# A change to a kernel

A Trainium2 kernel in Tile. Each change is traced through the code before it is run; then its result is given, and at the end why.

## The inputs

From the reference program:

~~~python
D_MODEL = 2048
BATCH = 1
SEQ = 512
DEPTH = 1
N_MIXERS = 4
PLE_DIM = 256
EPS = 1e-6
BLOCK = 128
SWA_HEADS = 32
SWA_KV_HEADS = 4
SWA_HEAD_DIM = 64
SWA_GROUP = SWA_HEADS // SWA_KV_HEADS
SWA_WIDTH = SWA_HEADS * SWA_HEAD_DIM
SWA_KV_WIDTH = SWA_KV_HEADS * SWA_HEAD_DIM
WINDOW = 128
REL_BUCKETS = 32
REL_MAX_DIST = 128
CONV_WIDTH = D_MODEL
CONV_TAPS = 3
SSM_WIDTH = D_MODEL
SSM_GROUP = 16
SSM_STATE = 64
SSM_GROUPS = SSM_WIDTH // SSM_GROUP
DT_MIN = 1e-3
DT_MAX = 1e-1
FOX_HEADS = 32
FOX_HEAD_DIM = 64
FOX_WIDTH = FOX_HEADS * FOX_HEAD_DIM
kernel_name = 'hybrid_swa_conv_s5_fox_trunk'
~~~

The reference program's inputs, by name, type and shape:

~~~text
x: float32 [1, 512, 2048]
p: float32 [1, 1, 512, 256]
norm_g: float32 [1, 2048]
final_g: float32 [2048]
rel_bias: float32 [32, 32]
swa_w_in: float32 [1, 2048, 4608]
swa_w_out: float32 [1, 2048, 2048]
swa_sinks: float32 [1, 32]
conv_w_in: float32 [0, 2048, 8192]
conv_kernel: float32 [0, 3, 2048]
conv_w_out: float32 [0, 2048, 2048]
ssm_w_in: float32 [0, 2048, 4096]
ssm_lam_re: float32 [0, 128, 64]
ssm_lam_im: float32 [0, 128, 64]
ssm_log_dt: float32 [0, 128]
ssm_b_re: float32 [0, 128, 64, 16]
ssm_b_im: float32 [0, 128, 64, 16]
ssm_c_re: float32 [0, 128, 16, 64]
ssm_c_im: float32 [0, 128, 16, 64]
ssm_d: float32 [0, 2048]
ssm_w_glu: float32 [0, 2048, 4096]
ssm_b_glu: float32 [0, 4096]
ssm_w_out: float32 [0, 2048, 2048]
fox_w_in: float32 [0, 2048, 8192]
fox_w_fg: float32 [0, 2048, 32]
fox_b_fg: float32 [0, 32]
fox_w_out: float32 [0, 2048, 2048]
ple_proj: float32 [1, 256, 2048]
ple_norm: float32 [1, 2048]
ple_gate: float32 [1, 2048, 2048]
~~~

## The kernel

This version passes the check below. Parts that the changes do not touch are left out, as marked.

~~~python
from contextlib import ExitStack
from functools import partial as partial_of
import numpy as np
import concourse.bass as bass
import concourse.tile as tile
from concourse import mybir
from concourse.masks import make_identity
from concourse._compat import with_exitstack
F32 = mybir.dt.float32
F32R = mybir.dt.float32r
AF = mybir.ActivationFunctionType
ALU = mybir.AluOpType
AX = mybir.AxisListType
PSUM = bass.MemoryType.PSUM
D = 2048
S = 512
P = 128
KC = D // P
NB = S // P
HEADS = 32
KVH = 4
HD = 64
PAIRS = HEADS // 2
TWOS = PAIRS // 2
HB = P // 2
UNITS = S // HB
QB = P // 4
KEYS = P + QB
BUCKETS = 32
MAX_DIST = 128
WINDOW = 128
PLE = 256
EPS = 1e-6
MASKED = -3.0e38
TOEP = 384
WARM = 37
PAD = 48
def bucket_of(dist):
    exact = BUCKETS // 2
    d = np.maximum(dist, 1).astype(np.float32)
    large = exact + (
        np.log(d / exact) / np.log(MAX_DIST / exact) * (BUCKETS - exact)
    ).astype(np.int32)
    large = np.minimum(large, BUCKETS - 1)
    return np.where(dist < exact, dist, large).astype(np.int32)
@with_exitstack
def trunk_kernel(ctx: ExitStack, tc: tile.TileContext, a: dict):
    nc = tc.nc
    def pool(name, bufs=1, **kw):
        return ctx.enter_context(tc.tile_pool(name=name, bufs=bufs, **kw))
    ctx.enter_context(tc.manual_schedule(engines={mybir.EngineType.PE, mybir.EngineType.SP}))
# ... lines 52 to 54 left out
    others = {"s": banks_s.enter_context(tc.tile_pool(name="psum_s", bufs=2, space=PSUM))}
    const.tile([P, PAD], F32, name="pad")
    pn = const.tile([P, KC], F32, name="pn")
    whole = pool("whole", bufs=4)
    wpool = pool("wpool", bufs=3)
    acts = pool("acts", bufs=KC // 2)
    mid = ExitStack()
    more = mid.enter_context(tc.tile_pool(name="more", bufs=KC // 2))
    def quarter(name):
        return whole.tile([P, 4, S], F32, tag="quarter", name=name)
    def bank(name, tag):
        return others.get(tag, psum).tile([P, 512], F32, tag=tag, name=name)
    WE = 1024
    class Weights:
        def __init__(self, ahead):
            self.srcs, self.ahead, self.raw, self.made = [], ahead, [], []
        def add(self, src):
            self.srcs.append(src)
        def load(self, upto):
            for i in range(len(self.raw), upto):
                self.raw.append(wpool.tile([P, WE], F32, tag="wraw", name=f"wraw{i}"))
                nc.sync.dma_start(self.raw[i], self.srcs[i])
        def _make(self, i):
            self.load(i + 1)
            raw = self.raw[i]
            hi = wpool.tile([P, WE], F32R, tag="whi", name=f"whi{i}")
            lo = wpool.tile([P, WE], F32R, tag="wlo", name=f"wlo{i}")
            nc.scalar.copy(hi, raw)
            nc.vector.tensor_sub(lo, raw, hi.bitcast(F32))
            self.made.append(tuple(t.rearrange("p (k c) -> p k c", k=8) for t in (hi, lo)))
        def get(self, i):
            while len(self.made) <= min(i + self.ahead, len(self.srcs) - 1):
                self._make(len(self.made))
            return self.made[i]
    W = Weights(ahead=2)
    def mm3(ps, sh, sl, mh, ml, first, last, more=False):
        nc.tensor.matmul(ps, sh, mh, start=first, stop=False, skip_group_check=more)
        nc.tensor.matmul(ps, sh, ml, start=False, stop=False, skip_group_check=more)
        nc.tensor.matmul(ps, sl, mh, start=False, stop=last, skip_group_check=more)
    sinkb = const.tile([P, TWOS], F32, name="sinkb")
    ident = const.tile([P, P], F32, name="ident")
    make_identity(nc, ident)
    warm = const.tile([P, 1], F32, name="warm")
    nc.vector.memset(warm, 1.0)
    nc.scalar.activation(warm, warm, AF.Sqrt)
    ones = nc.const_aps.tensor(1.0, [P, P], mybir.dt.bfloat16)
    warm_ps = bank("warm_ps", "p")
    for _ in range(WARM):
        nc.tensor.matmul(warm_ps[:, :P], ones, ones, start=True, stop=True)
    xh, xl = [], []
    q_ps = {t: bank(f"qps{t}", "p") for t in range(2)}
    kt_ps = [bank(f"ktps{t}", "s") for t in range(2)]
    v_ps = [bank(f"vps{t}", "ttoo"[t]) for t in range(NB)]
    rstd1 = const.tile([P, NB], F32, name="rstd1")
    ssq1 = const.tile([P, NB], F32, name="ssq1")
    def run(gen):
        for _ in gen:
            pass
    def rsqrt_mean(out, ssq, n, nm):
        w = out.shape[-1]
        ms = const.tile([P, w], F32, name=f"ms_{nm}")
        rt = const.tile([P, w], F32, name=f"rt_{nm}")
        y = const.tile([P, w], F32, name=f"y_{nm}")
        t = const.tile([P, w], F32, name=f"t_{nm}")
        nc.vector.tensor_scalar(ms, ssq, 1.0 / n, EPS, op0=ALU.mult, op1=ALU.add)
        nc.scalar.activation(rt, ms, AF.Sqrt)
        yield
        nc.vector.reciprocal(y, rt)
        nc.vector.tensor_mul(t, y, y)
        nc.vector.tensor_mul(t, t, ms)
        nc.vector.tensor_scalar(t, t, -0.5, 1.5, op0=ALU.mult, op1=ALU.add)
        nc.vector.tensor_mul(out, y, t)
    q_at = {int(0.5 + 3.516 * (c // 2)) - 2 + c % 2: c for c in range(2, PAIRS)}
    kinds, g = [], 0
    for m in range(2 * PAIRS - 2):
        if m in q_at:
            kinds.append(("q", q_at[m]))
        else:
            kinds.append(("g", g))
            g += 1
    for kind, c in kinds:
        for n in range(2):
            W.add(a["w_gate_in" if kind == "g" else "w_q"][c][:, n * WE : (n + 1) * WE])
    kvq = mid.enter_context(tc.tile_pool(name="kvq", bufs=1))
    rb = kvq.tile([P, S], F32, name="rb")
    pre = ExitStack()
    start_pool = pre.enter_context(tc.tile_pool(name="start", bufs=3))
    for k in range(KC):
        both = start_pool.tile([P, 2, 768], F32R, tag="w0s", name=f"w0s{k}")
        wh, wl = both[:, 0], both[:, 1]
        xg = start_pool.tile([P, S + 1], F32, tag="xr", name=f"xr{k}")
        nc.sync.dma_start(xg, a["xT"][k * P : (k + 1) * P, :])
        xr, g1 = xg[:, :S], xg[:, S:]
        w0 = start_pool.tile([P, 768], F32, tag="w0", name=f"w0_{k}")
# ... lines 149 to 152 left out
        h = room.tile([P, S], F32R, tag="ah", name=f"xh{k}")
        l = room.tile([P, S], F32R, tag="al", name=f"xl{k}")
# ... lines 155 to 192 left out
        if k == 9:
            run(rsqrt_mean(rstd1, ssq1, D, "r1"))
            rdram = tc.dram_tile([NB, P], F32, name="rdram")
            nc.gpsimd.dma_start(rdram.rearrange("t p -> p t"), rstd1)
            nc.gpsimd.dma_start(rb, rdram.rearrange("t p -> (t p)").partition_broadcast(P))
        if k == 10:
            for h in range(4):
                nc.sync.dma_start(sinkb[QB * h : QB * h + QB], a["sinks"][h].partition_broadcast(QB))
            nc.sync.dma_start(pn, a["ple_norm"])
    W.load(3)
    W.get(0)
    Q = {}
    def evac_q(c, ps):
        d, u = divmod(c, 2)
        if u == 0:
            Q[d] = kvq.tile([P, S // QB, 4, QB], F32R, tag="q", name=f"q{d}", bufs=2)
        nc.vector.scalar_tensor_tensor(out=ps, in0=ps, scalar=HD ** -0.5, in1=rb, op0=ALU.mult, op1=ALU.mult)
        halves = slice(0, 64), slice(64, 128)
        for e in range(2):
            src = ps[halves[e]].rearrange("p (s q) -> p s q", q=QB)
            hi, lo = Q[d][halves[e], :, 2 * u + e], Q[d][halves[1 - e], :, 2 * u + e]
            nc.scalar.copy(hi, src)
            nc.vector.tensor_sub(lo, src, hi.bitcast(F32))
    seam = ExitStack()
    seam.enter_context(
        tc.manual_schedule(engines={getattr(mybir.EngineType, v) for v in ("PE", "SP", "DVE", "Activation")})
    )
    for c in range(2):
        evac_q(c, q_ps[c])
    kt = [kvq.tile([P, S], F32, name=f"kt{t}") for t in range(2)]
    K = {}
    def make_key(h):
        t, e = divmod(h, 2)
        k = K[h] = kvq.tile([P, 2, S], F32R, tag="k", name=f"k{h}", bufs=2)
        same = slice(64 * e, 64 * e + 64)
        for o in (slice(0, 64), slice(64, 128)):
            nc.scalar.copy(k[o, 0], kt[t][same])
        for o in (slice(0, 64), slice(64, 128)):
            nc.vector.tensor_sub(k[o, 1], kt[t][same], k[same, 0].bitcast(F32))
    heads = lambda v: v.rearrange("p (h d) -> p h d", h=KVH)
    V = [kvq.tile([P, KVH, 2, HD], F32R, name=f"V{t}") for t in range(NB)]
    def split(dst, v):
        nc.scalar.copy(dst[:, :, 0, :], heads(v))
        nc.vector.tensor_sub(dst[:, :, 1, :], heads(v), dst[:, :, 0, :].bitcast(F32))
    nc.vector.tensor_mul(kt[0], kt_ps[0], rb)
    make_key(0)
    nc.vector.tensor_mul(kt[1], kt_ps[1], rb)
    full = quarter("values").rearrange("p k (t c) -> p (k t) c", t=2)
    values = [full[:, t] for t in range(NB)]
    for t in range(NB):
        nc.vector.tensor_scalar_mul(values[t], v_ps[t][:, :256], rstd1[:, t : t + 1])
        nc.vector.scalar_tensor_tensor(
            out=values[t], in0=v_ps[t][:, 256:], scalar=rstd1[:, t : t + 1], in1=values[t], op0=ALU.mult, op1=ALU.add
        )
    split(V[0], values[0])
    seam.close()
    misc = quarter("misc")
    relb, tvec = misc[:HEADS, 1, :BUCKETS], misc[:HEADS, 2, :TOEP]
    nc.gpsimd.dma_start(relb, a["rel"])
    nc.gpsimd.memset(tvec, MASKED)
    exact = BUCKETS // 2
    bk = bucket_of(np.arange(WINDOW))
    nc.gpsimd.tensor_copy(tvec[:, P - 1 : P - 1 + exact], relb[:, :exact])
    for b in range(exact, BUCKETS):
        d = np.nonzero(bk == b)[0]
        if len(d):
            lo, n = P - 1 + int(d.min()), len(d)
            nc.gpsimd.tensor_copy(tvec[:, lo : lo + n], relb[:, b : b + 1].to_broadcast([HEADS, n]))
    tdram = tc.dram_tile([HEADS, TOEP], F32, name="tdram")
    nc.gpsimd.dma_start(tdram, tvec)
    pre.close()
    banks_s.close()
    spsum = mid.enter_context(tc.tile_pool(name="psum_w", bufs=1, space=PSUM))
    apool = mid.enter_context(tc.tile_pool(name="attn", bufs=1, reuse_waits="tile"))
    U, T, PT, O, gates, biases = {}, {}, {}, {}, {}, {}
    DV = apool.tile([P, NB - 1, 2, KVH * 2 * HD], F32R, name="DV")
    apool.tile([P, 8], F32, name="pad2")
    diffs = {}
    def make_diff(n):
        if n == 1:
            diffs["all"] = quarter("diffs").rearrange("p k t -> p (k t)")
        w = KVH * HD
        v = values[0] if n == 3 else diffs["all"][:, 3 * S + (n - 1) * w : 3 * S + n * w]
        lower, upper = slice(0, HB), slice(HB, P)
        nc.gpsimd.tensor_sub(v[lower], values[n][lower], values[n - 1][lower])
        nc.gpsimd.tensor_sub(v[upper], values[n - 1][upper], values[n][upper])
        dst = diffs["all"][:, (n - 1) * S : n * S].bitcast(F32R)
        split(dst.rearrange("p (h l d) -> p h l d", h=KVH, l=2), v)
    def spread_diff(n):
        src = diffs["all"][:, (n - 1) * S : n * S]
        for b in range(2):
            for o in range(2):
                nc.sync.dma_start(DV[HB * o : HB * o + HB, n - 1, b].bitcast(F32), src[HB * b : HB * b + HB])
    def first_chores(i):
        if i == 0:
            for n in range(1, NB):
                make_diff(n)
        if 1 <= i < NB:
            split(V[i], values[i])
            spread_diff(i)
    def load_bias(d):
        biases[d] = apool.tile([P, KEYS], F32, tag="bias", name=f"bias{d}", bufs=2)
        for h in range(4):
            src = bass.AP(
                tensor=tdram.tensor, offset=tdram.offset + (4 * d + h) * TOEP + P - QB, ap=[[1, QB], [1, KEYS]]
            )
            nc.sync.dma_start(biases[d][QB * h : QB * h + QB], src)
    def scores(i):
        d, g = divmod(i, UNITS)
        if g == 4 and d + 1 < TWOS:
            load_bias(d + 1)
        key = K[d // 2]
        s_ps = spsum.tile([P, 2, S], F32, tag="w", name=f"s{i}")
        number = [min(2 * g + u + 1, 5) * QB for u in range(2)]
        for u in range(2):
            first, n = max(2 * g + u - 4, 0) * QB, number[u]
            st = Q[d][:, 2 * g + u].rearrange("p h q -> p (h q)")
            nc.tensor.matmul(s_ps[:, u, : 2 * n], st, key[:, :, first : first + n], start=True, stop=True)
        W = KEYS + 2
        t = apool.tile([P, 2, W], F32, tag="t", name=f"t{i}", bufs=3)
        at = t[:, 0, 0:1]
        def two(of, stride, n):
            return bass.AP(tensor=at.tensor, offset=at.offset + of, ap=[at.ap[0], [stride, 2], [1, n]])
        late = QB if g >= 2 else 0
        seen = [t[:, 0, 0 : P + 1], t[:, 1, 1 + late : P + 2 + late] if late else t[:, 1, 0 : P + 1]]
        both = two(0, W + 1 + late if late else W, P + 1)
        pr = [t[:, u, 1 + late * u : 1 + late * u + P] for u in range(2)]
        nc.gpsimd.tensor_copy(two(0, W + W - 1 if late else W, 1), sinkb[:, d : d + 1].unsqueeze(1).to_broadcast([P, 2, 1]))
        bias = biases[d][:, ::-1]
        if g < 2:
            for u, n in enumerate(number):
                if n < P:
                    nc.gpsimd.memset(t[:, u, 1 + n : 1 + P], MASKED)
                nc.vector.tensor_add(t[:, u, 1 : 1 + n], s_ps[:, u, :n], bias[:, KEYS - n :])
            for u, n in enumerate(number):
                nc.vector.tensor_add(t[:, u, 1 : 1 + n], s_ps[:, u, n : 2 * n], t[:, u, 1 : 1 + n])
        else:
            x = t[:, :, 1 : 1 + KEYS]
            nc.vector.tensor_add(x, s_ps[:, :, :KEYS], bias.unsqueeze(1).to_broadcast([P, 2, KEYS]))
            nc.vector.tensor_add(x, s_ps[:, :, KEYS : 2 * KEYS], x)
            nc.vector.tensor_max(two(1, W + P, QB), t[:, :, 1 : 1 + QB], t[:, :, 1 + P : 1 + KEYS])
        sm = apool.tile([P, 24], F32, tag="sm", name=f"sm{i}", bufs=4)
        nc.vector.tensor_reduce(sm[:, 0:2], both, axis=AX.X, op=ALU.max, negate=True)
        for u in range(2):
            su = seen[u]
            nc.scalar.activation(su, su, AF.Exp, bias=sm[:, u : u + 1], accum_out=sm[:, 2 + u : 3 + u])
        nc.vector.reciprocal(sm[:, 4:6], sm[:, 2:4])
        T[i] = apool.tile([P, 2, P], F32, tag="pr", name=f"pr{i}", bufs=3)
        for u in range(2):
            out, src = T[i][:, u], pr[u]
            if late and (g + u) % 2:
                out = out.rearrange("p (h k) -> p h k", h=2)[:, ::-1]
                src = src.rearrange("p (h k) -> p h k", h=2)
            nc.scalar.mul(out, src, sm[:, 4 + u : 5 + u])
    def turn(i):
        d, g = divmod(i, UNITS)
        pr = T.pop(i)
        pt = bank(f"pt{i}", "t")[:, :256]
        for u in range(2):
            nc.tensor.transpose(pt[:, u * P : (u + 1) * P], pr[:, u, :], ident)
        r = apool.tile([P, 2, 256], F32R, tag="r", name=f"r{i}", bufs=2)
        rh, rl = (r[:, l].rearrange("p (h u q) -> p u h q", h=4, u=2) for l in range(2))
        src = pt.rearrange("p (u h q) -> p u h q", u=2, h=4)
        nc.scalar.copy(rh, src)
        nc.vector.tensor_sub(rl, src, rh.bitcast(F32))
        own = None
        if g >= 2:
            own = apool.tile([P, 2, 256], F32R, tag="own", name=f"own{i}", bufs=2)
            rows = slice(0, P) if g % 2 else slice(0, HB)
            flat = lambda v: v[rows].rearrange("p l (u q) -> p (l u) q", q=HB)
            sign = -1 if g % 2 else 1
            nc.gpsimd.affine_select(
                out=flat(own), in_=flat(r).bitcast(F32), pattern=[[0, 8], [sign, HB]], compare_op=ALU.is_ge, fill=0.0,
                base=-HB - 1 if g % 2 else 0, channel_multiplier=-sign,
            )
            here, there = slice(HB, P), slice(0, HB)
            if g % 2 == 0:
                here, there = there, here
            nc.scalar.copy(own[there, 0], own[here, 1].bitcast(F32))
        PT[i] = (r, own)
    def weigh(i):
        d, g = divmod(i, UNITS)
        n, b = divmod(g, 2)
        kv = d // 2
        r, own = PT.pop(i)
        if g == 0:
            U[d] = apool.tile([P, 2, S], F32, tag="u", name=f"u{d}", bufs=3)
        if b == 0:
            O[d] = bank(f"o{i}", "o").rearrange("p (b u e q) -> p b u e q", b=2, u=2, e=2)
        ops = O[d]
        out = ops[:, b].rearrange("p u e q -> p (u e q)")
        first = V[0 if n == 0 else n - 1 + b][:, kv]
        for low in range(2):
            nc.tensor.matmul(out, first, r[:, low], start=low == 0, stop=own is None and low == 1)
        if own is not None:
            nc.tensor.matmul(
                out, DV[:, n - 1, b, kv * 2 * HD : (kv + 1) * 2 * HD], own[:, 0], start=False, stop=True
            )
        if b:
            tmp = apool.tile([P, 2, 2, HB], F32, tag="tmp", name=f"tmp{i}", bufs=1)
            dst = U[d][:, :, n * P : (n + 1) * P].rearrange("p u (b q) -> p b u q", b=2)
            for e, (o, x) in enumerate(((slice(0, 64), slice(64, 128)), (slice(64, 128), slice(0, 64)))):
                nc.scalar.copy(tmp[o], ops[x, :, :, e, :])
                nc.vector.tensor_add(dst[o], ops[o, :, :, e, :], tmp[o])
        if g == UNITS - 1:
            for c in (2 * d, 2 * d + 1):
                weighed.add(c)
                if c in open_gates:
                    due.append(c)
    weighed, open_gates, due = set(), set(), []
    ah, al = {}, {}
    def gate_value():
        c = due.pop(0)
        src = gates[c // 4][:, c % 4, :]
        nc.vector.scalar_tensor_tensor(
            out=src, in0=src, scalar=0.5, in1=U[c // 2][:, c % 2], op0=ALU.mult, op1=ALU.mult
        )
    def open_gate(c, ps):
        x = gates[c // 4][:, c % 4, :]
        nc.vector.tensor_mul(x, ps, rb)
        nc.scalar.activation(ps, x, AF.Tanh, scale=0.5)
        nc.vector.scalar_tensor_tensor(out=x, in0=ps, scalar=1.0, in1=x, op0=ALU.add, op1=ALU.mult)
        open_gates.add(c)
        if c in weighed:
            due.append(c)
    def blk(t):
        return slice(t * P, (t + 1) * P)
    rooms = []
    ORDER_OUT, ORDER_PLE = (1, 7, 2, 6, 5, 3, 4), (2, 7, 1, 6, 5, 3, 4)
    summed, copies, adds = {}, [], []
    def block(nm, r, c, jj, m):
        return a[nm][2 * (c - 1) + jj, 4 * (r - 1) + m]
    SUMS = [("w_out", 7), ("w_out", 5), ("w_out", 6), ("ple_gate", 7), ("ple_gate", 5)]
    for nm, p in SUMS:
# ... lines 427 to 432 left out
    SUM_STEPS = 2 * len(copies) + 6
    def sum_weights(i):
        if i % 2 == 0 and i // 2 < len(copies):
            nc.sync.dma_start(*copies[i // 2])
        elif i % 2 == 1 and 0 <= i // 2 - 3 < len(adds):
            nc.gpsimd.dma_start(*adds[i // 2 - 3], accum_op=ALU.add, max_dma_last_dim=8192)
    class Pieces:
        def __init__(self):
            self.specs, self.base, self.made, self.grown, self.due = [], {}, {}, {}, []
        def add(self, kind, srcs, key=None):
            self.specs.append((kind, srcs, key))
        def _prepare(self, i):
            kind, src, key = self.specs[i]
            if kind == "grow":
                t = self.grown[key]
                nc.gpsimd.dma_start(t, src, accum_op=ALU.add)
            else:
                if kind == "seed":
                    t = self.grown[key] = rooms[0].tile([P, WE], F32, tag="grown", name=f"grown{i}", bufs=8)
                else:
                    t = wpool.tile([P, WE], F32, tag="wraw", name=f"braw{i}")
                nc.sync.dma_start(t.rearrange("p (k c) -> p k c", k=2) if kind == "proj" else t, src)
            self.base[i] = t
        def _split(self, i):
            raw = self.base.pop(i)
            hi = wpool.tile([P, WE], F32R, tag="whi", name=f"bhi{i}")
            lo = wpool.tile([P, WE], F32R, tag="wlo", name=f"blo{i}")
            nc.scalar.copy(hi, raw)
            nc.vector.tensor_sub(lo, raw, hi.bitcast(F32))
            self.made[i] = tuple([t[:, :512], t[:, 512:]] for t in (hi, lo))
        def split_last(self, k, hi, lo):
            i = len(self.specs) - 8 + k
            raw = self.base.pop(i)
            nc.scalar.copy(hi, raw)
            nc.vector.tensor_sub(lo, raw, hi.bitcast(F32))
            self.made[i] = tuple([t[:, :512], t[:, 512:]] for t in (hi, lo))
        done = 0
        def ahead(self, i):
            last = len(self.specs) - 9
            for n in range(max(i, 0), min(i + 6, last) + 1):
                kind = self.specs[n][0]
                if n not in self.base and n >= self.done and kind != "grow" and (kind == "seed" or n <= i + 3):
                    self._prepare(n)
            while self.done <= min(i + 2, last):
                self._split(self.done)
                self.done += 1
        def get(self, i):
            self.ahead(i)
            key = self.specs[i][2]
            if key is not None:
                n = next((n for n in range(i + 1, len(self.specs)) if self.specs[n][2] == key), None)
                if n is not None:
                    self.due.append((i + 6, n))
            while self.due and self.due[0][0] <= i:
                self._prepare(self.due.pop(0)[1])
            return self.made.pop(i)
    B = Pieces()
    def add_stage(nm, order):
        at = {}
        def add_embeds(p, jj):
            if nm == "ple_gate" and p in (1, 5, 3, 4):
                j = jj + 2 * (p in (5, 3))
                B.add("proj", a["ple_proj"].rearrange("(k p) d -> p k d", p=P)[:, :, j * 512 : (j + 1) * 512])
# ... lines 496 to 515 left out
    class Forms:
        def __init__(self, quarters, nm):
            self.q, self.nm, self.made = quarters, nm, {}
        def steps(self, p):
            self.made[p] = []
            for h in range(2):
                a11, a21 = self.q[h][:, :, :256], self.q[h][:, :, 256:]
                a12, a22 = self.q[2 + h][:, :, :256], self.q[2 + h][:, :, 256:]
                if self.nm == "o":
                    src, sub = {
                        1: (a11, None), 7: (a11, (a21, a11)), 2: (a12, None), 6: (a11, (a22, a11)),
                        5: (a21, (a21, a22)), 3: (a12, (a12, a11)), 4: (a22, None),
                    }[p]
                else:
                    src, sub = {
                        2: (a12, None), 7: (a21, (a21, a11)), 1: (a11, None), 6: (a21, (a22, a21)),
                        5: (a11, (a11, a21)), 3: (a12, (a12, a21)), 4: (a22, None),
                    }[p]
                if sub:
                    nc.vector.tensor_sub(src, *sub)
                    yield
                for n in range(2):
                    v = src[:, 2 * n : 2 * n + 2]
                    fh = acts.tile([P, 2, 256], F32R, tag="ah", name=f"fh{self.nm}{p}_{h}{n}")
                    fl = acts.tile([P, 2, 256], F32R, tag="al", name=f"fl{self.nm}{p}_{h}{n}")
                    if p == 1:
                        nc.scalar.mul(fh, v, -1.0)
                        nc.vector.scalar_tensor_tensor(
                            out=fl, in0=v, scalar=-1.0, in1=fh.bitcast(F32), op0=ALU.mult, op1=ALU.subtract
                        )
                    else:
                        nc.scalar.copy(fh, v)
                        nc.vector.tensor_sub(fl, v, fh.bitcast(F32))
                    self.made[p].append((fh, fl))
                    yield
    out_forms = Forms(gates, "o")
    first_form = out_forms.steps(1)
    def projections():
        for m, (kind, c) in enumerate(kinds):
            ps = bank(f"{kind}ps{c}", "p")
            for k in range(KC):
                if m == len(kinds) - 1 and k % 8 == 0:
                    B.ahead(k // 8 - 2)
                if m == len(kinds) - 1 and 2 <= k:
                    next(first_form, None)
                wh, wl = W.get(2 * m + k // 8)
                mm3(ps, wh[:, k % 8, :], wl[:, k % 8, :], xh[k], xl[k], k == 0, k == KC - 1)
                if k == KC - 1:
                    if kind == "q":
                        evac_q(c, ps)
                    else:
                        g = c // 4
                        if c % 4 == 0:
                            gates[g] = quarter(f"gate{g}")
                        open_gate(c, ps)
                yield
    proj = projections()
    during = ExitStack()
    during.enter_context(
        tc.manual_schedule(engines={getattr(mybir.EngineType, v) for v in ("PE", "SP", "Pool")})
    )
    load_bias(0)
    for _ in range(KC):
        next(proj)
    blocks = TWOS * UNITS
    left = KC * (len(kinds) - 1)
    for i in range(blocks + 3):
        if 2 <= i < blocks + 2:
            turn(i - 2)
        if 3 <= i:
            weigh(i - 3)
        if i < blocks:
            scores(i)
            first_chores(i)
            if i in (6, 20, 36):
                make_key(1 + i // 16)
        todo = left // (blocks + 2 - i) if i < blocks + 2 else 0
        left -= todo
        for n in range(todo):
            if n == 5 and due:
                gate_value()
            next(proj)
        if i < blocks:
            for n in range(i * SUM_STEPS // blocks, (i + 1) * SUM_STEPS // blocks):
                sum_weights(n)
    for _ in proj:
        pass
    while due:
        gate_value()
    during.close()
    mid.close()
    others["s"] = pool("psum_s2", space=PSUM, bufs=2, reuse_waits="tile")
    late = pool("late", reuse_waits="tile")
    rooms.append(late)
    x1 = [late.tile([P, NB, 512], F32, name=f"x1_{j}") for j in range(4)]
    fg = late.tile([P, D], F32, name="fg")
    pTh = late.tile([P, 2, S], F32R, name="pTh")
    pTl = late.tile([P, 2, S], F32R, name="pTl")
    ssq2 = const.tile([P, NB, 4], F32, name="ssq2")
    ssq3 = const.tile([P, NB, 5], F32, name="ssq3")
    chain = {}
    def banks(p, jj, nm):
        if p in (6, 5, 3):
            return chain[jj]
        tag = ("to" if p in (7, 2) else "sp")[jj]
        ps = [bank(f"{nm}{p}_{jj}_{tb}", tag) for tb in range(2)]
        if p == 1:
            chain[jj] = ps
        return ps
    later = []
    def some_later(parts):
        for _ in range(-(-len(later) // parts)):
            later.pop(0)()
    def unit(p, jj, at, forms, todo):
        ps = banks(p, jj, forms.nm)
        f = forms.made[p]
# ... lines 632 to 642 left out
    def load_x(j):
        nc.sync.dma_start(x1[j], a["x"].rearrange("(t p) d -> p t d", p=P)[:, :, j * 512 : (j + 1) * 512])
    def partial(nm):
        return late.tile([P, 2, 2, 512], F32, tag="partial", name=nm, bufs=2)
    def squares(t, j):
        junk = late.tile([P, 512], F32, tag="junk", name=f"junk{j}_{t}", bufs=3)
        nc.scalar.activation(junk, x1[j][:, t, :], AF.Square, accum_out=ssq2[:, t, j : j + 1])
    hT = {}
    def turn(kp, th, tag):
        g = kp // 2
        if g not in hT:
            hT[g] = quarter(f"hT{g}")
        tp = bank(f"tp{kp}_{th}", tag)
        for n in range(2):
            k = 2 * kp + n
            for tb in range(2):
                src = x1[k // 4][:, 2 * th + tb, (k % 4) * P : (k % 4 + 1) * P]
                nc.tensor.transpose(tp[:, (2 * n + tb) * P : (2 * n + tb + 1) * P], src, ident)
        for n in range(2):
            k = 2 * kp + n
            nc.scalar.mul(hT[g][:, k % 4, th * 256 : th * 256 + 256], tp[:, n * 256 : n * 256 + 256], pn[:, k : k + 1])
# ... lines 664 to 683 left out
    for n, p in enumerate(ORDER_OUT):
        nxt = out_forms.steps(ORDER_OUT[n + 1]) if n < 6 else iter(())
        for jj in range(2):
            later.extend(held.pop(waiting.get((p, jj)), ()))
            calls = iter(range(4))
            def todo():
                part = x_at.get((p, jj, next(calls)))
                if part is not None:
                    load_x(part)
                next(nxt, None)
                if p == 4:
                    for tag in "to":
                        if turns:
                            turn(*turns.pop(0), tag)
                    if jj:
                        next(ple_first, None)
# ... lines 700 to 712 left out
    rstd2 = const.tile([P, NB], F32, name="rstd2")
    ss2 = const.tile([P, NB], F32, name="ss2")
    pT = wpool.tile([P, WE], F32, tag="wraw", name="pT").rearrange("p (k t) -> p k t", k=2)
# ... lines 716 to 718 left out
    done = {t: 0 for t in range(NB)}
    def embed(t, w, tag, c=slice(0, 512)):
        e_ps = bank(f"e{t}_{done[t]}", tag)
        for k in range(2):
            mm3(e_ps[:, c], pTh[:, k, blk(t)], pTl[:, k, blk(t)], w[0][k][:, c], w[1][k][:, c], k == 0, k == 1)
        return e_ps
    def gated(t, j, zin, z, e_ps, c=slice(0, 512)):
        n = done[t]
        done[t] += 1
        xt = x1[j][:, t, c]
        nc.scalar.activation(z, zin, AF.Sigmoid, scale=rstd2[:, t : t + 1])
        yield
        nc.vector.tensor_mul(z, e_ps[:, c], z)
        nc.vector.tensor_add(xt, xt, z)
        yield
        if (t, j) != (3, 1):
            nc.scalar.activation(z, xt, AF.Square, accum_out=ssq3[:, t, n : n + 1])
        else:
            nc.vector.scalar_tensor_tensor(
                out=z, in0=xt, scalar=1.0, in1=xt, op0=ALU.mult, op1=ALU.mult, accum_out=ssq3[:, t, n : n + 1]
            )
    def gain(j):
        return fg[:, j * 512 : (j + 1) * 512]
    def by_gain(t, j):
        nc.vector.tensor_mul(x1[j][:, t, :], x1[j][:, t, :], gain(j))
    def store(t, j, queue=nc.sync):
        queue.dma_start(a["out"][t * P : (t + 1) * P, j * 512 : (j + 1) * 512], x1[j][:, t, :])
    def row(t, j, yn):
        xt = x1[j][:, t, :]
        nc.vector.scalar_tensor_tensor(out=xt, in0=xt, scalar=yn, in1=gain(j), op0=ALU.mult, op1=ALU.mult)
    s2, s7 = partial("s2"), partial("s7")
    turns = [(kp, 1) for kp in range(4)]
    def gate(p, jj, ps, e):
        zs = []
        for tb in range(2):
            v2, v7 = s2[:, jj, tb], s7[:, jj, tb]
            if p == 2:
                nc.scalar.copy(v2, ps[tb])
            elif p == 7:
                nc.scalar.copy(v7, ps[tb])
            elif p == 1:
# ... lines 760 to 766 left out
            else:
                zs.append((tb, 2 + jj, ps[tb], late.tile([P, 512], F32, tag="junk", name=f"z{jj}_{tb}", bufs=3)))
        return [gated(*z, e[z[0]]) for z in zs]
    def gate_later(*v):
        zs = gate(*v)
        later[:0] = [partial_of(next, z, None) for _ in range(3) for z in zs]
    spare = late.tile([P, 2 * WE], F32R, name="spare")
    rooms4 = {}
    early = {(5, 0, 3): 0, (5, 1, 2): 1, (5, 1, 3): 2, (3, 0, 1): 3, (3, 0, 3): 4, (3, 1, 0): 5, (3, 1, 2): 6}
    def split_last(k):
        if k == 0:
            B.split_last(k, spare[:, :WE], spare[:, WE:])
            return
        if k % 2:
            rooms4[(k - 1) // 2] = quarter(f"last{k}").rearrange("p k t -> p (k t)").bitcast(F32R)
        lo = late.tile([P, WE], F32R, tag="grown", name=f"low{k}", bufs=8)
        B.split_last(k, rooms4[(k - 1) // 2][:, (k - 1) % 2 * WE : ((k - 1) % 2 + 1) * WE], lo)
    for n, p in enumerate(ORDER_PLE[:-1]):
# ... lines 785 to 791 left out
        for jj in range(2):
            calls = iter(range(4))
            def todo():
                k = early.get((p, jj, next(calls)))
                if turns:
# ... lines 797 to 818 left out
    f = ple_forms.made[4]
    def block(jj, tb, tag, e_tag, c=slice(0, 512)):
        ps = bank(f"last{jj}_{tb}_{c.start}", tag)
        for k in range(8):
            fh, fl = f[k // 2]
            bh, bl = B.made[at_ple[4, jj] + k // 2]
            mm3(ps[:, c], fh[:, k % 2, blk(tb)], fl[:, k % 2, blk(tb)], bh[k % 2][:, c], bl[k % 2][:, c], k == 0, k == 7)
        e_ps = embed(2 + tb, w[jj], e_tag, c)
        z = s2[:, jj, tb, c]
        def opened():
            nc.vector.tensor_sub(z, ps[:, c], z)
            return gated(2 + tb, jj, z, z, e_ps, c)
        return opened
# ... lines 832 to 839 left out
    yn2 = const.tile([P, 3], F32, name="yn2")
    ssum = const.tile([P, 3], F32, name="ssum")
# ... lines 842 to 877 left out
    base, ms, rt, im, ys, nw, yn = (const.tile([P, 1], F32, name=f"{v}_3") for v in ("base", "ms", "rt", "im", "ys", "nw", "yn"))
# ... lines 879 to 892 left out
    lastsq = ssq3[:, 3, n - 1 : n]
    nc.scalar.activation(rt, lastsq, AF.Sqrt, scale=1.0 / D, bias=base)
    nc.vector.scalar_tensor_tensor(out=ms, in0=lastsq, scalar=1.0 / D, in1=base, op0=ALU.mult, op1=ALU.add)
    nc.vector.reciprocal(im, ms)
    nc.scalar.mul(ys, rt, im)
    nc.vector.scalar_tensor_tensor(out=nw, in0=rt, scalar=im, in1=rt, op0=ALU.mult, op1=ALU.mult)
    nc.vector.tensor_scalar(nw, nw, -0.5, 1.5, op0=ALU.mult, op1=ALU.add)
    nc.scalar.mul(yn, ys, nw)
    def scaled(x):
        nc.vector.tensor_scalar(x, x, ys, nw, op0=ALU.mult, op1=ALU.mult)
    xs = [x1[j][:, 3, :] for j in range(4)]
    scaled(xs[0])
    store(3, 0)
    nc.scalar.mul(xs[2], xs[2], yn)
    store(3, 2)
    scaled(xs[1][:, :256])
    nc.vector.scalar_tensor_tensor(
        out=xs[1][:, 256:], in0=xs[1][:, 256:], scalar=yn, in1=gain(1)[:, 256:], op0=ALU.mult, op1=ALU.mult
    )
    store(3, 1)
    nc.scalar.mul(xs[3][:, :256], xs[3][:, :256], yn)
    scaled(xs[3][:, 256:])
    store(3, 3, nc.scalar)
def laid_out(i):
    f = lambda v: np.ascontiguousarray(v)
    w = np.asarray(i["swa_w_in"])[0]
    tiles = lambda v: f(v.reshape(KC, P, -1, P).transpose(2, 1, 0, 3).reshape(-1, P, KC * P))
    quads = lambda v: f(
        np.asarray(v).reshape(8, 2, P, 4, 512).transpose(3, 0, 2, 1, 4).reshape(4, 8, P, 1024)
    )
    qw = HEADS * HD
    kvw = KVH * HD
    x = np.asarray(i["x"])[0]
    cols = lambda v: f(np.asarray(v).reshape(KC, P).T)
    return {
        "x": f(x),
        "xT": f(np.concatenate([x.T, np.asarray(i["norm_g"][0])[:, None]], axis=1)),
        "w_first": f(
            np.concatenate([w[:, qw : qw + 2 * kvw], w[:, : 2 * P]], axis=1).reshape(KC, P, 768)
        ),
        "w_q": tiles(w[:, :qw]),
        "w_gate_in": tiles(w[:, qw + 2 * kvw :]),
        "w_out": quads(np.asarray(i["swa_w_out"])[0]),
        "ple_gate": quads(np.asarray(i["ple_gate"])[0]),
        "ple_norm": cols(i["ple_norm"][0]),
        "final_g": f(i["final_g"]),
        "rel": f(np.asarray(i["rel_bias"]).T),
        "sinks": f(np.asarray(i["swa_sinks"])[0].reshape(TWOS, 4).T),
        "pT": f(np.asarray(i["p"])[0, 0].T.reshape(2, P, S).transpose(1, 0, 2)),
        "ple_proj": f(np.asarray(i["ple_proj"])[0]),
    }
def kernel(**inputs):
# ... lines 945 to 948 left out
    for name, v in laid_out(inputs).items():
        arrays[f"in_{name}"] = v
        aps[name] = nc.dram_tensor(f"in_{name}", v.shape, mybir.dt.from_np(v.dtype), kind="ExternalInput").ap()
    aps["out"] = nc.dram_tensor("out_0", (S, D), F32, kind="ExternalOutput").ap()
    with tile.TileContext(nc) as tc, tc.manual_schedule(engines={mybir.EngineType.PE}):
# ... lines 954 to 957 left out
~~~

## The check

Each version is built for the chip and then run in the instruction-level simulator with its race detector on. The run must end, and the outputs must be finite and agree with the reference within bounds. A version can fail by a data race, a semaphore race, a deadlock, NaN or inf, wrong values, a read of memory that it has not written, or a refusal by the build. The simulator fills memory that was never written with NaN and refuses most reads of bytes that still belong to an earlier tile. Tile gives a tile its slot at its first write; tiles of one tag take their slots in the order in which the code first writes them, while other ready work may be reordered; a deadlock over slots is found when the kernel is built. The race detector takes semaphore waits and drains, with what follows from them, as order. Queue order serves between TensorE's matmuls and transposes, except in the row-tile case below; on another engine it does not order a compute instruction's write after an earlier compute instruction's read, whatever the distance. It also counts as data races, when nothing orders them, two engines on one PSUM bank and 32-partition quadrant, reads included; two matmuls from different row tiles of one tiling mode into one bank and quadrant; and two Pool instructions in which different Q7 cores both read or both write the same 16 partitions, the cores being counted from each operand's start partition. A wait on an engine's compute instruction covers its earlier compute instructions. Most reads of SBUF or PSUM bytes last written under another tensor's name are refused, padding included.

## Change 1, to the kernel above

~~~diff
--- before.py
+++ after.py
@@ -68,6 +68,7 @@
     class Weights:
         def __init__(self, ahead):
             self.srcs, self.ahead, self.raw, self.made = [], ahead, [], []
+            self.todo, self.asked, self.apart = [], 0, False
         def add(self, src):
             self.srcs.append(src)
         def load(self, upto):
@@ -83,8 +84,11 @@
             nc.vector.tensor_sub(lo, raw, hi.bitcast(F32))
             self.made.append(tuple(t.rearrange("p (k c) -> p k c", k=8) for t in (hi, lo)))
         def get(self, i):
-            while len(self.made) <= min(i + self.ahead, len(self.srcs) - 1):
-                self._make(len(self.made))
+            while self.asked <= min(i + self.ahead, len(self.srcs) - 1):
+                self.todo.append(partial_of(self._make, self.asked))
+                self.asked += 1
+            while self.todo and not (self.apart and i < len(self.made)):
+                self.todo.pop(0)()
             return self.made[i]
     W = Weights(ahead=2)
     def mm3(ps, sh, sl, mh, ml, first, last, more=False):
@@ -124,7 +128,7 @@
         nc.vector.tensor_mul(t, t, ms)
         nc.vector.tensor_scalar(t, t, -0.5, 1.5, op0=ALU.mult, op1=ALU.add)
         nc.vector.tensor_mul(out, y, t)
-    q_at = {int(0.5 + 3.516 * (c // 2)) - 2 + c % 2: c for c in range(2, PAIRS)}
+    q_at = {int(0.5 + 3.516 * (c // 2)) - 3 + c % 2: c for c in range(2, PAIRS)}
     kinds, g = [], 0
     for m in range(2 * PAIRS - 2):
         if m in q_at:
@@ -206,36 +210,50 @@
         d, u = divmod(c, 2)
         if u == 0:
             Q[d] = kvq.tile([P, S // QB, 4, QB], F32R, tag="q", name=f"q{d}", bufs=2)
-        nc.vector.scalar_tensor_tensor(out=ps, in0=ps, scalar=HD ** -0.5, in1=rb, op0=ALU.mult, op1=ALU.mult)
         halves = slice(0, 64), slice(64, 128)
-        for e in range(2):
-            src = ps[halves[e]].rearrange("p (s q) -> p s q", q=QB)
-            hi, lo = Q[d][halves[e], :, 2 * u + e], Q[d][halves[1 - e], :, 2 * u + e]
-            nc.scalar.copy(hi, src)
-            nc.vector.tensor_sub(lo, src, hi.bitcast(F32))
-    seam = ExitStack()
-    seam.enter_context(
-        tc.manual_schedule(engines={getattr(mybir.EngineType, v) for v in ("PE", "SP", "DVE", "Activation")})
+        def scaled():
+            nc.vector.scalar_tensor_tensor(out=ps, in0=ps, scalar=HD ** -0.5, in1=rb, op0=ALU.mult, op1=ALU.mult)
+        def split(low):
+            for e in range(2):
+                src = ps[halves[e]].rearrange("p (s q) -> p s q", q=QB)
+                hi, lo = Q[d][halves[e], :, 2 * u + e], Q[d][halves[1 - e], :, 2 * u + e]
+                if low:
+                    nc.vector.tensor_sub(lo, src, hi.bitcast(F32))
+                else:
+                    nc.scalar.copy(hi, src)
+        return scaled, partial_of(split, False), partial_of(split, True)
+    during = ExitStack()
+    during.enter_context(
+        tc.manual_schedule(
+            engines={getattr(mybir.EngineType, v) for v in ("PE", "SP", "DVE", "Activation", "Pool")}
+        )
     )
     for c in range(2):
-        evac_q(c, q_ps[c])
+        for part in evac_q(c, q_ps[c]):
+            part()
     kt = [kvq.tile([P, S], F32, name=f"kt{t}") for t in range(2)]
     K = {}
     def make_key(h):
         t, e = divmod(h, 2)
         k = K[h] = kvq.tile([P, 2, S], F32R, tag="k", name=f"k{h}", bufs=2)
         same = slice(64 * e, 64 * e + 64)
-        for o in (slice(0, 64), slice(64, 128)):
-            nc.scalar.copy(k[o, 0], kt[t][same])
-        for o in (slice(0, 64), slice(64, 128)):
-            nc.vector.tensor_sub(k[o, 1], kt[t][same], k[same, 0].bitcast(F32))
+        def part(low):
+            for o in (slice(0, 64), slice(64, 128)):
+                if low:
+                    nc.vector.tensor_sub(k[o, 1], kt[t][same], k[same, 0].bitcast(F32))
+                else:
+                    nc.scalar.copy(k[o, 0], kt[t][same])
+        return partial_of(part, False), partial_of(part, True)
     heads = lambda v: v.rearrange("p (h d) -> p h d", h=KVH)
     V = [kvq.tile([P, KVH, 2, HD], F32R, name=f"V{t}") for t in range(NB)]
     def split(dst, v):
-        nc.scalar.copy(dst[:, :, 0, :], heads(v))
-        nc.vector.tensor_sub(dst[:, :, 1, :], heads(v), dst[:, :, 0, :].bitcast(F32))
+        return (
+            lambda: nc.scalar.copy(dst[:, :, 0, :], heads(v)),
+            lambda: nc.vector.tensor_sub(dst[:, :, 1, :], heads(v), dst[:, :, 0, :].bitcast(F32)),
+        )
     nc.vector.tensor_mul(kt[0], kt_ps[0], rb)
-    make_key(0)
+    for part in make_key(0):
+        part()
     nc.vector.tensor_mul(kt[1], kt_ps[1], rb)
     full = quarter("values").rearrange("p k (t c) -> p (k t) c", t=2)
     values = [full[:, t] for t in range(NB)]
@@ -244,8 +262,8 @@
         nc.vector.scalar_tensor_tensor(
             out=values[t], in0=v_ps[t][:, 256:], scalar=rstd1[:, t : t + 1], in1=values[t], op0=ALU.mult, op1=ALU.add
         )
-    split(V[0], values[0])
-    seam.close()
+    for part in split(V[0], values[0]):
+        part()
     misc = quarter("misc")
     relb, tvec = misc[:HEADS, 1, :BUCKETS], misc[:HEADS, 2, :TOEP]
     nc.gpsimd.dma_start(relb, a["rel"])
@@ -277,19 +295,21 @@
         nc.gpsimd.tensor_sub(v[lower], values[n][lower], values[n - 1][lower])
         nc.gpsimd.tensor_sub(v[upper], values[n - 1][upper], values[n][upper])
         dst = diffs["all"][:, (n - 1) * S : n * S].bitcast(F32R)
-        split(dst.rearrange("p (h l d) -> p h l d", h=KVH, l=2), v)
+        diffs[n] = split(dst.rearrange("p (h l d) -> p h l d", h=KVH, l=2), v)
     def spread_diff(n):
         src = diffs["all"][:, (n - 1) * S : n * S]
         for b in range(2):
             for o in range(2):
                 nc.sync.dma_start(DV[HB * o : HB * o + HB, n - 1, b].bitcast(F32), src[HB * b : HB * b + HB])
-    def first_chores(i):
-        if i == 0:
-            for n in range(1, NB):
-                make_diff(n)
-        if 1 <= i < NB:
-            split(V[i], values[i])
-            spread_diff(i)
+    def first_chores(i, step):
+        if step == 0 and i < NB - 1:
+            make_diff(i + 1)
+        if step and 1 <= i < NB:
+            diffs[i][step - 1]()
+            if step == 2:
+                spread_diff(i)
+        if step and 1 <= i - 2 < NB:
+            split(V[i - 2], values[i - 2])[step - 1]()
     def load_bias(d):
         biases[d] = apool.tile([P, KEYS], F32, tag="bias", name=f"bias{d}", bufs=2)
         for h in range(4):
@@ -318,11 +338,13 @@
         both = two(0, W + 1 + late if late else W, P + 1)
         pr = [t[:, u, 1 + late * u : 1 + late * u + P] for u in range(2)]
         nc.gpsimd.tensor_copy(two(0, W + W - 1 if late else W, 1), sinkb[:, d : d + 1].unsqueeze(1).to_broadcast([P, 2, 1]))
+        for u, n in enumerate(number):
+            if n < P:
+                nc.gpsimd.memset(t[:, u, 1 + n : 1 + P], MASKED)
+        yield
         bias = biases[d][:, ::-1]
         if g < 2:
             for u, n in enumerate(number):
-                if n < P:
-                    nc.gpsimd.memset(t[:, u, 1 + n : 1 + P], MASKED)
                 nc.vector.tensor_add(t[:, u, 1 : 1 + n], s_ps[:, u, :n], bias[:, KEYS - n :])
             for u, n in enumerate(number):
                 nc.vector.tensor_add(t[:, u, 1 : 1 + n], s_ps[:, u, n : 2 * n], t[:, u, 1 : 1 + n])
@@ -333,10 +355,13 @@
             nc.vector.tensor_max(two(1, W + P, QB), t[:, :, 1 : 1 + QB], t[:, :, 1 + P : 1 + KEYS])
         sm = apool.tile([P, 24], F32, tag="sm", name=f"sm{i}", bufs=4)
         nc.vector.tensor_reduce(sm[:, 0:2], both, axis=AX.X, op=ALU.max, negate=True)
+        yield
         for u in range(2):
             su = seen[u]
             nc.scalar.activation(su, su, AF.Exp, bias=sm[:, u : u + 1], accum_out=sm[:, 2 + u : 3 + u])
+        yield
         nc.vector.reciprocal(sm[:, 4:6], sm[:, 2:4])
+        yield
         T[i] = apool.tile([P, 2, P], F32, tag="pr", name=f"pr{i}", bufs=3)
         for u in range(2):
             out, src = T[i][:, u], pr[u]
@@ -355,6 +380,7 @@
         src = pt.rearrange("p (u h q) -> p u h q", u=2, h=4)
         nc.scalar.copy(rh, src)
         nc.vector.tensor_sub(rl, src, rh.bitcast(F32))
+        yield
         own = None
         if g >= 2:
             own = apool.tile([P, 2, 256], F32R, tag="own", name=f"own{i}", bufs=2)
@@ -365,11 +391,13 @@
                 out=flat(own), in_=flat(r).bitcast(F32), pattern=[[0, 8], [sign, HB]], compare_op=ALU.is_ge, fill=0.0,
                 base=-HB - 1 if g % 2 else 0, channel_multiplier=-sign,
             )
+        PT[i] = (r, own)
+        yield
+        if own is not None:
             here, there = slice(HB, P), slice(0, HB)
             if g % 2 == 0:
                 here, there = there, here
             nc.scalar.copy(own[there, 0], own[here, 1].bitcast(F32))
-        PT[i] = (r, own)
     def weigh(i):
         d, g = divmod(i, UNITS)
         n, b = divmod(g, 2)
@@ -388,6 +416,7 @@
             nc.tensor.matmul(
                 out, DV[:, n - 1, b, kv * 2 * HD : (kv + 1) * 2 * HD], own[:, 0], start=False, stop=True
             )
+        yield
         if b:
             tmp = apool.tile([P, 2, 2, HB], F32, tag="tmp", name=f"tmp{i}", bufs=1)
             dst = U[d][:, :, n * P : (n + 1) * P].rearrange("p u (b q) -> p b u q", b=2)
@@ -398,23 +427,26 @@
             for c in (2 * d, 2 * d + 1):
                 weighed.add(c)
                 if c in open_gates:
-                    due.append(c)
-    weighed, open_gates, due = set(), set(), []
-    ah, al = {}, {}
-    def gate_value():
-        c = due.pop(0)
+                    chores.append(partial_of(gate_value, c))
+    weighed, open_gates = set(), set()
+    chores = []
+    def gate_value(c):
         src = gates[c // 4][:, c % 4, :]
         nc.vector.scalar_tensor_tensor(
             out=src, in0=src, scalar=0.5, in1=U[c // 2][:, c % 2], op0=ALU.mult, op1=ALU.mult
         )
     def open_gate(c, ps):
         x = gates[c // 4][:, c % 4, :]
-        nc.vector.tensor_mul(x, ps, rb)
-        nc.scalar.activation(ps, x, AF.Tanh, scale=0.5)
-        nc.vector.scalar_tensor_tensor(out=x, in0=ps, scalar=1.0, in1=x, op0=ALU.add, op1=ALU.mult)
-        open_gates.add(c)
-        if c in weighed:
-            due.append(c)
+        def opened():
+            nc.vector.scalar_tensor_tensor(out=x, in0=ps, scalar=1.0, in1=x, op0=ALU.add, op1=ALU.mult)
+            open_gates.add(c)
+            if c in weighed:
+                chores.append(partial_of(gate_value, c))
+        return (
+            lambda: nc.vector.tensor_mul(x, ps, rb),
+            lambda: nc.scalar.activation(ps, x, AF.Tanh, scale=0.5),
+            opened,
+        )
     def blk(t):
         return slice(t * P, (t + 1) * P)
     rooms = []
@@ -551,7 +583,10 @@
     out_forms = Forms(gates, "o")
     first_form = out_forms.steps(1)
     def projections():
+        parts = {}
         for m, (kind, c) in enumerate(kinds):
+            while any(v in chores for v in parts.get(m - 2, ())):
+                chores.pop(0)()
             ps = bank(f"{kind}ps{c}", "p")
             for k in range(KC):
                 if m == len(kinds) - 1 and k % 8 == 0:
@@ -561,53 +596,70 @@
                 wh, wl = W.get(2 * m + k // 8)
                 mm3(ps, wh[:, k % 8, :], wl[:, k % 8, :], xh[k], xl[k], k == 0, k == KC - 1)
                 if k == KC - 1:
-                    if kind == "q":
-                        evac_q(c, ps)
-                    else:
-                        g = c // 4
-                        if c % 4 == 0:
-                            gates[g] = quarter(f"gate{g}")
-                        open_gate(c, ps)
+                    if kind == "g" and c % 4 == 0:
+                        gates[c // 4] = quarter(f"gate{c // 4}")
+                    parts[m] = (evac_q if kind == "q" else open_gate)(c, ps)
+                    chores.extend(parts[m])
                 yield
     proj = projections()
-    during = ExitStack()
-    during.enter_context(
-        tc.manual_schedule(engines={getattr(mybir.EngineType, v) for v in ("PE", "SP", "Pool")})
-    )
     load_bias(0)
-    for _ in range(KC):
+    W.apart = True
+    for n in range(KC):
         next(proj)
+        if n % 4 == 3 and W.todo:
+            W.todo.pop(0)()
     blocks = TWOS * UNITS
     left = KC * (len(kinds) - 1)
+    def some(of, n=1):
+        for _ in range(min(n, len(of))):
+            of.pop(0)()
+    softmax = iter(())
     for i in range(blocks + 3):
-        if 2 <= i < blocks + 2:
-            turn(i - 2)
-        if 3 <= i:
-            weigh(i - 3)
-        if i < blocks:
-            scores(i)
-            first_chores(i)
-            if i in (6, 20, 36):
-                make_key(1 + i // 16)
+        before, softmax = softmax, scores(i) if i < blocks else iter(())
+        turned = turn(i - 2) if 2 <= i < blocks + 2 else iter(())
+        value = weigh(i - 3) if 3 <= i else iter(())
+        next(turned, None)
+        next(value, None)
+        next(softmax, None)
+        next(turned, None)
+        next(before, None)
+        next(softmax, None)
+        first_chores(i, 0)
+        if i in (6, 20, 36):
+            chores.extend(make_key(1 + i // 16))
         todo = left // (blocks + 2 - i) if i < blocks + 2 else 0
         left -= todo
-        for n in range(todo):
-            if n == 5 and due:
-                gate_value()
-            next(proj)
+        for n in range(max(todo, 6)):
+            if n < todo:
+                next(proj)
+            if n == 0:
+                first_chores(i, 1)
+                some(W.todo)
+                some(chores, 2 if len(chores) > 3 else 1)
+            elif n == 2:
+                next(value, None)
+            elif n == 3:
+                next(turned, None)
+                next(softmax, None)
+            elif n == 4:
+                first_chores(i, 2)
+                some(chores)
+            elif n == 5:
+                next(softmax, None)
         if i < blocks:
             for n in range(i * SUM_STEPS // blocks, (i + 1) * SUM_STEPS // blocks):
                 sum_weights(n)
     for _ in proj:
         pass
-    while due:
-        gate_value()
+    while chores:
+        some(chores)
     during.close()
     mid.close()
     others["s"] = pool("psum_s2", space=PSUM, bufs=2, reuse_waits="tile")
     late = pool("late", reuse_waits="tile")
     rooms.append(late)
-    x1 = [late.tile([P, NB, 512], F32, name=f"x1_{j}") for j in range(4)]
+    x1s = late.tile([P, 4, NB, 512], F32, name="x1s")
+    x1 = [x1s[:, j] for j in range(4)]
     fg = late.tile([P, D], F32, name="fg")
     pTh = late.tile([P, 2, S], F32R, name="pTh")
     pTl = late.tile([P, 2, S], F32R, name="pTl")
@@ -741,8 +793,8 @@
         return fg[:, j * 512 : (j + 1) * 512]
     def by_gain(t, j):
         nc.vector.tensor_mul(x1[j][:, t, :], x1[j][:, t, :], gain(j))
-    def store(t, j, queue=nc.sync):
-        queue.dma_start(a["out"][t * P : (t + 1) * P, j * 512 : (j + 1) * 512], x1[j][:, t, :])
+    def store(t, j):
+        nc.sync.dma_start(a["out"][t * P : (t + 1) * P, j * 512 : (j + 1) * 512], x1[j][:, t, :])
     def row(t, j, yn):
         xt = x1[j][:, t, :]
         nc.vector.scalar_tensor_tensor(out=xt, in0=xt, scalar=yn, in1=gain(j), op0=ALU.mult, op1=ALU.mult)
@@ -901,18 +953,19 @@
     def scaled(x):
         nc.vector.tensor_scalar(x, x, ys, nw, op0=ALU.mult, op1=ALU.mult)
     xs = [x1[j][:, 3, :] for j in range(4)]
+    def scaled_by_gain(x, c):
+        nc.vector.scalar_tensor_tensor(out=x, in0=x, scalar=yn, in1=gain(1)[:, c], op0=ALU.mult, op1=ALU.mult)
     scaled(xs[0])
     store(3, 0)
     nc.scalar.mul(xs[2], xs[2], yn)
-    store(3, 2)
     scaled(xs[1][:, :256])
-    nc.vector.scalar_tensor_tensor(
-        out=xs[1][:, 256:], in0=xs[1][:, 256:], scalar=yn, in1=gain(1)[:, 256:], op0=ALU.mult, op1=ALU.mult
+    scaled_by_gain(xs[1][:, 256:], slice(256, 512))
+    nc.sync.dma_start(
+        a["out"][3 * P :, 512 : 3 * 512].rearrange("p (j c) -> p j c", j=2), x1s[:, 1:3, 3, :]
     )
-    store(3, 1)
     nc.scalar.mul(xs[3][:, :256], xs[3][:, :256], yn)
     scaled(xs[3][:, 256:])
-    store(3, 3, nc.scalar)
+    store(3, 3)
 def laid_out(i):
     f = lambda v: np.ascontiguousarray(v)
     w = np.asarray(i["swa_w_in"])[0]
~~~

### Trace

**Step 1. Hunks, in order.**
- `Weights`: `get` queues `_make` calls in `todo`; tags `wraw`, `whi`, `wlo`, 3 slots each.
- `q_at`: each Q projection moves one position earlier.
- `evac_q`: returns three callables; tag `q` (2 slots), PSUM tag `p`.
- `seam` goes; `during` opens earlier, with PE, SP, DVE, Activation and Pool in manual order.
- `make_key`, `split`: return pairs of callables; tag `k` (2 slots), `V`.
- `make_diff`, `first_chores`: spread over i = 0..5; `values`, `diffs`, `DV`.
- `scores`, `turn`, `weigh`: become generators; tags `w`, `t`, `sm`, `pr`, `r`, `own`, `o`, `u`, `tmp`. The MASKED memset moves ahead of the first yield.
- `gate_value`, `open_gate`: feed `chores`; `quarter` tiles.
- `projections` and the main loop: drain `chores` and `W.todo`.
- `x1s`: one [P,4,NB,512] tile for four; the last two middle stores become one DMA; `store` loses its queue argument.

**Step 2. Weight slots.** `W.get(0)` runs with `apart` False, so `todo` is emptied and weights 0, 1, 2 are made. At m=0, k=8, `get(1)` asks for 3. It is popped at n=11 and takes the slot of weight 0, whose matmuls (k 0..7) are already issued. A later request comes every 8 projection steps and an iteration pops one per 7 steps. If late, `not (self.apart and i < len(self.made))` forces the make before `return self.made[i]`.

The end needs care because `B.ahead(-2)` writes `whi` at m=29, k=0. `get(57)` is loop step 441, which is i=62, n=6. Weight 59 is made at i=63, n=0. Step 449 (m=29, k=0) is i=64, n=0, so 59 precedes B's tile, and B0 takes the slot of 57, last read at m=28. No tile is written before its predecessor's reads are issued.

**Step 3. `q_at` by hand.** c=2,3 → 1,2; 4,5 → 4,5; 6,7 → 8,9; 8,9 → 11,12; 10,11 → 15,16; 12,13 → 18,19; 14,15 → 22,23. There are fourteen distinct keys, so 16 gates remain and `kinds` has 30 entries. `left` starts at 464, and `todo` is 7 through i=63 and 8 at i=64 and 65.

Does an earlier Q overwrite one still in use, with 2 slots? Projection m ends at loop step 16m, and iteration i covers steps 7i+1 to 7i+7. Q2: m=4, step 64, i=9; Q0 is last read at i=7. Q4: step 176, i=25 against 23. Q6: m=18, step 288, i=41, n=0 against Q4's last read at i=39. Q7: step 352, i=50 against 47. All are after.

Is each Q complete when read? Second halves end at i=4, 11, 20, 27, 36, 41 or later, and 52. For c=13, m=19 gives step 304, i=43, needed at 48. c=15 at i=52 is needed at 56. Three parts arrive per 16 steps and at least two `chores` are popped per iteration, so the backlog stays a few entries.

**Step 4. PSUM tag `p`.** The third callable of a projection is the last reader of its bank. Could matmul m start before the reader of m-2 is issued? `while any(v in chores for v in parts.get(m - 2, ()))` pops until all are gone, before `bank(...)`. The pool's printed tags fit two slots of `p`, `t`, `o` beside two `s` banks. For m=0 and 1 the predecessors are the `q_ps` banks, evacuated by `for part in evac_q(...)`.

**Step 5. Softmax stages.** In iteration i, `scores(i)` runs its matmuls at the first `next(softmax)`, its adds and max at the second, exp at n=3, reciprocal at n=5; the multiply is `next(before)` in i+1. Tag `w` has one slot: `s_ps(i)` is written after the adds of i-1 were issued in iteration i-1. `t(i)` (3 slots) replaces t(i-3), whose multiply was issued in i-2. `pr(i-1)` replaces pr(i-4), transposed at i-2. `T[i-2]` is set in i-1, before `T.pop` in i.

The memset guard is `n < P`: g=0 gives 32 and 64, g=1 gives 96 and 128, g≥2 gives 160. The set is unchanged, and columns 1+n..128 are disjoint from the sink column and from the first add. Both Pool writes start at partition 0, so each core keeps its own partitions.

**Step 6. `turn` and `weigh`.** r(i-2) is written first in iteration i, in the slot of r(i-4), read by `weigh(i-4)` in i-1. `PT` is set in the second stage and popped next iteration. `own[there, 0]` is filled at n=3, before `weigh` reads it in the next iteration. At i=66 `todo` is 0, but `range(max(todo, 6))` still reaches n=2, so `weigh(63)` finishes.

U has 3 slots. U[3] is first written by `weigh(25)` at iteration 28; gates 0 and 1 are opened by about i=7 and weighed at 10. U[7] is written at iteration 60; gates 8 and 9 are open after step 336 (i=47) and weighed at 42. The values are read long before. `opened` and `weigh` test each other's sets, so each `gate_value` is queued exactly once.

**Step 7. Keys, values, differences.** K2 is queued at i=20, K0 last read at 15; K3 at 36, K1 last read at 31. V1, V2, V3 are split at i=3, 4, 5; their first readers are `weigh(3)`, `weigh(5)`, `weigh(7)` at 6, 8, 10. DV for n=1, 2, 3 is sent at i=1, 2, 3, wanted at 5, 7, 9.

`make_diff(3)` overwrites `values[0]` at i=2. Its readers, `split(V[0], ...)` and `make_diff(1)`, are earlier, and its split at i=3 reads the new bytes. `gate1` takes a `quarter` slot at i=22, after `values` is finished.

**Step 8. In-order ACT and `first_form`.** At m=29, k=2 (i=64, n=2) ACT writes `fh` in an `acts` slot held by an `xh`. If `acts` held k≥8, ACT would wait for a matmul of i=65, while PE waits before it for `own(62)`, filled by ACT at i=64, n=3, behind `fh`: a cycle. The line choosing `room` is left out. With the first half, or alternate k, in `acts`, the releasing matmuls lie in i=64 ahead of that wait. The start at `2 <= k` fits early-released tiles. The gate values for c≤7 are complete long before. This stays an open risk, not a finding.

**Step 9. Tail.** `x1s` is 4·4·512·4 = 32768 bytes, equal to four 8192-byte tiles. Its first write comes after every `mid` tile's last use in code. The combined DMA has source [128,2,512] and destination columns 512..1535 split as j=2, matching j=1 and j=2. It follows the writes to xs[1] and xs[2]; both are in SBUF and the last dimension is contiguous. The Trainium skill's DMA page asks for completion waits on dependent transfers, and here the producers are compute instructions whose edges Tile generates. `gain(1)[:, 256:512]` equals the old slice. Any `store` call with a queue in the omitted lines cannot be seen.

**Step 10. Same-engine and bank hazards.** The deferred parts touch the same APs as before, and Tile emits the waits. The skill's PSUM page makes ACT and DVE collide on one bank and quadrant, reads included; in `evac_q` both copies now precede both subtractions, and Tile serializes same-bank pairs of two engines. Each DVE instruction in `make_key` has both SBUF inputs on `same`, hence one quadrant.

**Step 11. Weighing.** No certain fault was found. The riskiest new access is Q6's write at i=41 into Q4's slot, closed by `scores(39)` being the last reader; next is ACT's in-order `fh` write, resting on an unseen line. The forecast is a pass.

Verdict before the run: it passes the check (chance of passing: 80 in 100).

### Result

The version passed the check.

## Why change 1 passed

A near version read memory that it had not written, or went out of bounds:

~~~text
RuntimeError: Attempt to read data for sbuf tensor q1_1142 (id: 160) accessed memory that's partially uninitialized
~~~

From that version to this one:

~~~diff
--- before.py
+++ after.py
@@ -129,5 +129,5 @@
         nc.vector.tensor_scalar(t, t, -0.5, 1.5, op0=ALU.mult, op1=ALU.add)
         nc.vector.tensor_mul(out, y, t)
-    q_at = {int(0.5 + 3.516 * (c // 2)) - 2 + c % 2: c for c in range(2, PAIRS)}
+    q_at = {int(0.5 + 3.516 * (c // 2)) - 3 + c % 2: c for c in range(2, PAIRS)}
     kinds, g = [], 0
     for m in range(2 * PAIRS - 2):
~~~

The first place to break is the first read of `Q[1]`. `scores(8)` issues its matmul at the first `next(softmax, None)` of iteration 8, before that iteration drains `chores`. All three parts of projection c=3 must be popped by the end of iteration 7.

With `- 3 + c % 2`, c=3 is m=2 and ends on loop step 32 (i=4, n=3). Its parts are popped at i=4, n=4 and at i=5, n=0 and n=4.

With `- 2 + c % 2`, c=3 is m=3 and ends on step 48 (i=6, n=5). The queue then holds exactly three parts. `some(chores, 2 if len(chores) > 3 else 1)` takes one at i=7, n=0, and n=4 takes another. The last part, the `nc.vector.tensor_sub(lo, ...)`, is still a Python callable when the matmul reads `Q[1]`. This fits the message, which calls `q1` "partially uninitialized"; it does not name the reader, but the matmul in `scores` is the only printed read of `Q` outside `evac_q`, whose subtraction reads the `hi` part copied before it, and iteration 8 is the matmul's first read of `Q[1]`.

The deciding rule comes from the code and the message: no dependency can be tracked to a write that has not yet been emitted, and the simulator refuses the read.

On a chip. No chip run of this version is shown, and a pass in the simulator leaves that open.

The trace in hindsight. The forecast was right. Step 3 decided it: it places c=3 at m=2, its end at i=4, and compares completion with the first read. It never replays the queue up to i=8, where the near version fails by one part; the recount gives completion at i=5, n=4. Step 6 says gates 0 and 1 are "opened by about i=7"; gate 1 is opened at i=8, n=0, still before 10. Step 7 says `gate1` takes its slot at i=22; its parts are only queued there, at n=5, and its first write, which takes the slot, is popped at i=23, n=0, still after `values` is finished. Step 11 calls Q6's slot "the riskiest new access"; the near run shows a tight spot in the completion of `Q[1]`. Steps 4 and 8 rested on left-out lines (`psum`, `room`). The result settles the doubt about `first_form` for the build and simulator.

To carry over. When a change turns emitted writes into queued callables, replay the queue's length up to the first reader of each tile. Count the last part's pop, not the step at which the work was queued.
